# Final write-out of y_prompt: the last three tiles stored by indexed DMA that skips the rows owned by the held expert blocks

A Trainium2 kernel in raw Bass, reviewed for correctness before it was run.

## The reference

~~~python
import jax, jax.numpy as jnp
from jax import lax
import numpy as np
D_MODEL = 1024
BATCH = 1
SEQ = 1024
DEPTH = 1
DEC_BATCH = 8
DEC_SEQ = 1
PAST_LEN = 8192
PAGE_SIZE = 128
EPS = 1e-6
POOL_GROUPS = 4
POOL_IN = D_MODEL // 2
POOL_GC = POOL_IN // POOL_GROUPS
POOL_OUT_GC = D_MODEL // POOL_GROUPS
POOL_WINDOWS = (2, 4, 8, 16)
POOL_HIST = max(POOL_WINDOWS) - 1
RET_HEADS = 4
RET_DK = D_MODEL // 8
RET_DV = D_MODEL // RET_HEADS
RET_CHUNK = 128
ROPE_BASE = 10000.0
N_GROUPS = 4
EXPERTS_PER_GROUP = 8
N_EXPERTS = N_GROUPS * EXPERTS_PER_GROUP
TOP_K_EXPERT = 2
D_EXPERT = D_MODEL // 4
MOE_BLOCK = 128
QK_W = RET_HEADS * RET_DK
V_W = RET_HEADS * RET_DV
IN_SPLITS = (POOL_IN, POOL_IN + QK_W, POOL_IN + 2 * QK_W, POOL_IN + 2 * QK_W + V_W, POOL_IN + 2 * QK_W + V_W + D_MODEL)
IN_WIDTH = POOL_IN + 2 * QK_W + V_W + 2 * D_MODEL
kernel_name = 'hybrid_pool_retention_hmoe_step'
def rmsnorm(x, g):
    xf = x.astype(jnp.float32)
    inv = lax.rsqrt(jnp.mean(xf * xf, axis=-1, keepdims=True) + EPS)
    return (xf * inv * g.astype(jnp.float32)).astype(x.dtype)
def rotary(x, pos):
    half = x.shape[-1] // 2
    freqs = ROPE_BASE ** (-jnp.arange(half, dtype=jnp.float32) / half)
    ang = pos[:, None] * freqs[None, :]
    cos = jnp.cos(ang)[None, :, None, :]
    sin = jnp.sin(ang)[None, :, None, :]
    x1, x2 = x[..., :half], x[..., half:]
    return jnp.concatenate([x1 * cos - x2 * sin, x1 * sin + x2 * cos], axis=-1)
def pool_mixer(u, hist, hist_valid, w_pool, pool_scale):
    B, L, _ = u.shape
    full = jnp.concatenate([hist.astype(u.dtype), u], axis=1)
    valid = jnp.concatenate([hist_valid.astype(jnp.float32), jnp.ones((L,), jnp.float32)])
    cs = jnp.pad(jnp.cumsum(full.astype(jnp.float32), axis=1), ((0, 0), (1, 0), (0, 0)))
    cv = jnp.pad(jnp.cumsum(valid), (1, 0))
    hi = POOL_HIST + 1
    groups = []
    for g, w in enumerate(POOL_WINDOWS):
        sl = slice(g * POOL_GC, (g + 1) * POOL_GC)
        s = cs[:, hi:hi + L, sl] - cs[:, hi - w:hi - w + L, sl]
        n = cv[hi:hi + L] - cv[hi - w:hi - w + L]
        groups.append(s / n[None, :, None] - u[:, :, sl].astype(jnp.float32))
    pooled = jnp.stack(groups, axis=2)
    out = jnp.einsum('blgc,gcd->blgd', pooled, w_pool.astype(jnp.float32)).reshape(B, L, D_MODEL)
    out = out * pool_scale.astype(jnp.float32)
    new_hist = full[:, -POOL_HIST:]
    return out, new_hist
def retention(q, k, v, s0):
    B, L, H, _ = q.shape
    C = RET_CHUNK if L % RET_CHUNK == 0 else L
    n = L // C
    log_g = jnp.log(1.0 - jnp.exp2(-5.0 - jnp.arange(H, dtype=jnp.float32)))
    i = jnp.arange(C, dtype=jnp.float32)
    diff = i[:, None] - i[None, :]
    dmask = jnp.where(diff >= 0, jnp.exp(jnp.maximum(diff, 0.0)[None] * log_g[:, None, None]), 0.0)
    xi = jnp.exp((i[:, None] + 1.0) * log_g[None, :])
    zeta = jnp.exp((C - 1.0 - i)[:, None] * log_g[None, :])
    g_chunk = jnp.exp(C * log_g)
    def to_chunks(a):
        return jnp.moveaxis(a.reshape((B, n, C) + a.shape[2:]), 1, 0)
    def step(s, qkv):
        qc, kc, vc = qkv
        scores = jnp.einsum('bihk,bjhk->bhij', qc, kc) * dmask[None]
        o = (jnp.einsum('bhij,bjhv->bihv', scores, vc)
             + jnp.einsum('bihk,bhkv->bihv', qc, s) * xi[None, :, :, None])
        s = g_chunk[None, :, None, None] * s + jnp.einsum('bjhk,bjhv->bhkv', kc * zeta[None, :, :, None], vc)
        return s, o
    s_new, o = lax.scan(step, s0, (to_chunks(q), to_chunks(k), to_chunks(v)))
    o = jnp.moveaxis(o, 0, 1).reshape(B, L, H, v.shape[-1])
    return o, s_new
def head_group_norm(o, gain):
    B, L, H, DV = o.shape
    mu = jnp.mean(o, axis=-1, keepdims=True)
    var = jnp.mean(jnp.square(o - mu), axis=-1, keepdims=True)
    o = (o - mu) * lax.rsqrt(var + EPS)
    return o.reshape(B, L, H * DV) * gain.astype(jnp.float32)
def hier_moe(h, w_grp, w_exp, w1, w3, w2):
    T, D = h.shape
    logits_g = jnp.einsum('td,dg->tg', h, w_grp).astype(jnp.float32)
    p_grp = jax.nn.softmax(logits_g, axis=-1)
    g_idx = jnp.argmax(logits_g, axis=-1)
    p_g = jnp.take_along_axis(p_grp, g_idx[:, None], axis=1)[:, 0]
    logits_e = jnp.einsum('td,dge->tge', h, w_exp).astype(jnp.float32)
    le = jnp.take_along_axis(logits_e, g_idx[:, None, None], axis=1)[:, 0]
    top_v, top_i = lax.top_k(le, TOP_K_EXPERT)
    p_e = jax.nn.softmax(top_v, axis=-1)
    expert = g_idx[:, None] * EXPERTS_PER_GROUP + top_i
    weight = p_g[:, None] * p_e
    A = T * TOP_K_EXPERT
    a_exp = expert.reshape(A).astype(jnp.int32)
    a_w = weight.reshape(A)
    a_tok = jnp.repeat(jnp.arange(T, dtype=jnp.int32), TOP_K_EXPERT)
    order = jnp.argsort(a_exp)
    s_exp, s_tok, s_w = a_exp[order], a_tok[order], a_w[order]
    counts = jnp.bincount(a_exp, length=N_EXPERTS)
    padded = ((counts + MOE_BLOCK - 1) // MOE_BLOCK) * MOE_BLOCK
    pad_end = jnp.cumsum(padded)
    pad_start = pad_end - padded
    start = jnp.cumsum(counts) - counts
    slot = pad_start[s_exp] + (jnp.arange(A, dtype=jnp.int32) - start[s_exp])
    n_blocks = -(-A // MOE_BLOCK) + N_EXPERTS
    n_slots = n_blocks * MOE_BLOCK
    slot_tok = jnp.zeros((n_slots,), jnp.int32).at[slot].set(s_tok)
    slot_w = jnp.zeros((n_slots,), jnp.float32).at[slot].set(s_w)
    block_exp = jnp.minimum(jnp.searchsorted(pad_end, jnp.arange(n_blocks) * MOE_BLOCK, side='right'), N_EXPERTS - 1)
    def run_block(args):
        tok, w, e = args
        xb = h[tok]
        a = jax.nn.silu(xb @ w1[e]) * (xb @ w3[e])
        return ((a @ w2[e]).astype(jnp.float32) * w[:, None]).astype(h.dtype)
    out_blocks = lax.map(run_block, (slot_tok.reshape(n_blocks, MOE_BLOCK), slot_w.reshape(n_blocks, MOE_BLOCK), block_exp))
    return jax.ops.segment_sum(out_blocks.reshape(n_slots, D), slot_tok, num_segments=T)
def layer(x, pool_hist, pool_valid, ret_state, pos0, g_mix, w_in, w_pool, pool_scale, ret_gn, w_out, g_ffn, w_grp, w_exp, w1, w3, w2):
    B, L, _ = x.shape
    h = rmsnorm(x, g_mix)
    z = h @ w_in
    u, q, k, v, ga, gb = jnp.split(z, IN_SPLITS, axis=-1)
    pool_out, new_hist = pool_mixer(u, pool_hist, pool_valid, w_pool, pool_scale)
    pos = (pos0 + jnp.arange(L)).astype(jnp.float32)
    qf = rotary(q.astype(jnp.float32).reshape(B, L, RET_HEADS, RET_DK), pos)
    kf = rotary(k.astype(jnp.float32).reshape(B, L, RET_HEADS, RET_DK), pos) * (RET_DK ** -0.5)
    vf = v.astype(jnp.float32).reshape(B, L, RET_HEADS, RET_DV)
    ret, s_new = retention(qf, kf, vf, ret_state.astype(jnp.float32))
    ret_out = head_group_norm(ret, ret_gn)
    mixed = (jax.nn.sigmoid(ga.astype(jnp.float32)) * pool_out
             + jax.nn.sigmoid(gb.astype(jnp.float32)) * ret_out).astype(x.dtype)
    x = x + mixed @ w_out
    h2 = rmsnorm(x, g_ffn).reshape(B * L, D_MODEL)
    x = x + hier_moe(h2, w_grp, w_exp, w1, w3, w2).reshape(B, L, D_MODEL)
    return x, new_hist, s_new
def setup_inputs(seed: int = 0) -> dict:
    key = jax.random.key(seed)
    ks = jax.random.split(key, 18)
    def nrm(k, shape, scale):
        return jax.random.normal(k, shape, jnp.float32) * scale
    return {
        'x_prompt': nrm(ks[0], (BATCH, SEQ, D_MODEL), 1.0),
        'x_sample': nrm(ks[1], (DEC_BATCH, DEC_SEQ, D_MODEL), 1.0),
        'state_pool': nrm(ks[2], (DEPTH, DEC_BATCH, POOL_HIST, POOL_IN), 1.0),
        'state_ret': nrm(ks[3], (DEPTH, DEC_BATCH, RET_HEADS, RET_DK, RET_DV), 0.5),
        'g_mix': 1.0 + nrm(ks[4], (DEPTH, D_MODEL), 0.05),
        'w_in': nrm(ks[5], (DEPTH, D_MODEL, IN_WIDTH), D_MODEL ** -0.5),
        'w_pool': nrm(ks[6], (DEPTH, POOL_GROUPS, POOL_GC, POOL_OUT_GC), POOL_GC ** -0.5),
        'pool_scale': 1.0 + nrm(ks[7], (DEPTH, D_MODEL), 0.1),
        'ret_gn': 1.0 + nrm(ks[8], (DEPTH, D_MODEL), 0.05),
        'w_out': nrm(ks[9], (DEPTH, D_MODEL, D_MODEL), D_MODEL ** -0.5),
        'g_ffn': 1.0 + nrm(ks[10], (DEPTH, D_MODEL), 0.05),
        'w_grp': nrm(ks[11], (DEPTH, D_MODEL, N_GROUPS), D_MODEL ** -0.5),
        'w_exp': nrm(ks[12], (DEPTH, D_MODEL, N_GROUPS, EXPERTS_PER_GROUP), D_MODEL ** -0.5),
        'w1': nrm(ks[13], (DEPTH, N_EXPERTS, D_MODEL, D_EXPERT), D_MODEL ** -0.5),
        'w3': nrm(ks[14], (DEPTH, N_EXPERTS, D_MODEL, D_EXPERT), D_MODEL ** -0.5),
        'w2': nrm(ks[15], (DEPTH, N_EXPERTS, D_EXPERT, D_MODEL), D_EXPERT ** -0.5),
        'g_final': 1.0 + nrm(ks[16], (D_MODEL,), 0.05),
    }
def reference(x_prompt, x_sample, state_pool, state_ret, g_mix, w_in, w_pool, pool_scale, ret_gn, w_out, g_ffn, w_grp, w_exp, w1, w3, w2, g_final):
    bp = x_prompt.shape[0]
    yp, ys = x_prompt, x_sample
    pool_p, ret_p, pool_s, ret_s = [], [], [], []
    for l in range(DEPTH):
        params = (g_mix[l], w_in[l], w_pool[l], pool_scale[l], ret_gn[l], w_out[l], g_ffn[l], w_grp[l], w_exp[l], w1[l], w3[l], w2[l])
        yp, hp, sp = layer(yp, jnp.zeros((bp, POOL_HIST, POOL_IN), yp.dtype), jnp.zeros((POOL_HIST,), jnp.float32),
                           jnp.zeros((bp, RET_HEADS, RET_DK, RET_DV), jnp.float32), 0, *params)
        ys, hs, ss = layer(ys, state_pool[l], jnp.ones((POOL_HIST,), jnp.float32), state_ret[l], PAST_LEN, *params)
        pool_p.append(hp)
        ret_p.append(sp)
        pool_s.append(hs)
        ret_s.append(ss)
    y_prompt = rmsnorm(yp, g_final)
    y_sample = rmsnorm(ys, g_final)
    new_pool_prompt = jnp.stack(pool_p, axis=0)
    new_ret_prompt = jnp.stack(ret_p, axis=0)
    new_pool_sample = jnp.stack(pool_s, axis=0)
    new_ret_sample = jnp.stack(ret_s, axis=0)
    return (y_prompt, y_sample, new_pool_prompt, new_ret_prompt, new_pool_sample, new_ret_sample)
_drawn_inputs = setup_inputs
def setup_inputs(seed=0):
    import zlib
    import numpy as np
    out = dict(_drawn_inputs(seed))
    spreads = {}
    factors = {}
    for name, (base, spread) in spreads.items():
        noise = np.random.default_rng([zlib.crc32(name.encode()), seed]).standard_normal(out[name].shape)
        drawn = base * np.exp(spread * noise) if base else spread * noise
        out[name] = __import__('jax').numpy.asarray(drawn.astype(out[name].dtype))
    for name, factor in factors.items():
        out[name] = (out[name] * factor).astype(out[name].dtype)
    return out
~~~

## The kernel before

This version passed the check below.

Parts that the change does not touch are left out, as marked.

~~~python
from contextlib import ExitStack
import numpy as np
import concourse.bass as bass
from concourse import mybir
F32 = mybir.dt.float32
F32R = mybir.dt.float32r
BF16 = mybir.dt.bfloat16
I32 = mybir.dt.int32
U32 = mybir.dt.uint32
ALU = mybir.AluOpType
ACT = mybir.ActivationFunctionType
AX = mybir.AxisListType.X
P = 128
D = 1024
KT = D // P
SEQ, NB, NTOK = 1024, 8, 1032
NT = 9
CH = SEQ // P
TC = NTOK // 3
H = 4
DV = 256
EPS = 1e-6
HIST = 15
SPAN = HIST + SEQ + 16 * NB
LAST = NTOK - P
Q3 = 96
NE, EPG, FE = 32, 8, 256
SPILL = 16
HELD = 3
SR, SC = 8 * NB, D // 8
NBLK = NE + SPILL
SLOTS = 4
MAGIC = float(0x5F3759DF)
PAST = 8192
HCW = 2 * P + 16 + 8
HSTEP = 20
HS = 120 + HSTEP * KT
# ... lines 38 to 78 left out
IDENT, BEFORE, ONES, PLACE = 0, P, 2 * P, 3 * P
REV = 4 * P
THR = REV + 8
PAIR = THR + 8
LIVE = PAIR + 2 * NT
TILE = LIVE + 2 * NT
QMASK = TILE + 2 * NT
KMASK = QMASK + NB * 32
IOTA = KMASK + NB
MISC = IOTA + SPILL + 4
# ... lines 89 to 97 left out
class Steps:
    def __init__(self, eng, sem, carrier=None):
        self.eng, self.sem, self.carrier, self.base, self.n = eng, sem, carrier, 0, 0
    def do(self, ins):
        ins.then_inc(self.sem, 1)
        self.n += 1
        self.eng.wait_ge(self.sem, self.base + self.n)
        if self.carrier is not None:
            self.eng.sem_inc(self.carrier, 1)
# ... lines 107 to 115 left out
NEWTON = 5
# ... lines 117 to 124 left out
def step_kernel(nc, x_prompt, x_sample, state_pool, state_ret, g_mix, w_in, w_pool, pool_scale, ret_gn,
# ... lines 126 to 131 left out
    mixed_d = nc.dram_tensor("mixed_d", [NTOK, D], F32).ap()
    h2_d = nc.dram_tensor("h2_d", [NTOK, D], F32).ap()
    sum_d = nc.dram_tensor("sum_d", [NTOK, D], F32).ap()
    with ExitStack() as ctx:
        def sem(name):
            return ctx.enter_context(nc.semaphore(name))
        banks = [ctx.enter_context(nc.psum_tensor(f"bank{i}", [P, 512], F32)) for i in range(8)]
        base = -(-nc.sbuf_base // 32) * 32
        size = (nc.sbuf_top - base) // 32 * 32
        ctx.enter_context(nc.sbuf_tensor("arena", [P, size // 4], F32))
        whole = Region(nc, base, size)
        misc = whole.place("misc", [P, MISC], F32)
        small = whole.place("small", [P, 96], F32)
        bits = whole.place("bits", [P, 32], I32)
        at_hT = whole.at
        hT = [whole.place(n, [P, KT, NTOK], F32R) for n in ("hT_hi", "hT_lo")]
# ... lines 148 to 232 left out
        pair_w = rc.place("pair_w", [P, NT, 2], F32)
        idx_tok = rc.place("idx_tok", [P, NBLK], I32)
        idx_pair = rc.place("idx_pair", [P, NBLK], I32)
        spill = rc.place("spill", [P, 2 * SPILL + 1], I32)
        icol = [rc.place(f"icol{i}", [P, 1], I32) for i in range(2 * SLOTS)]
        slot_w = rc.place("slot_w", [P, NBLK], F32)
        w_split = rc.place("w_split", [P, 2 * NT, 3], F32)
        w_rest = rc.place("w_rest", [P, 2 * NT], F32)
        w_bf = nc.alloc_sbuf_tensor_at("w_bf", [P, 2 * NT], BF16, offset=rc.at)
        rc.at += -(-2 * NT * 2 // 32) * 32
        chosen = rc.place("chosen", [P, 2 * NT, NE], F32)
        pos = rc.place("pos", [P, 2 * NT], F32)
        both_b = nc.alloc_sbuf_tensor_at("both_b", [P, NT, NE], BF16, offset=rc.at)
# ... lines 246 to 264 left out
        ov_t8 = rs_.place("ov_t8", [P, 2 * NT, 8], F32)
        ov_vec = rs_.place("ov_vec", [P, 8, NBLK], F32)
        ov_hot = nc.alloc_sbuf_tensor_at("ov_hot", [P, 2 * NT, P], BF16, offset=rs_.at)
        rs_.at += 2 * NT * P * 2
        ov_planes = nc.alloc_sbuf_tensor_at("ov_planes", [P, 2 * NT, 6 * SPILL], BF16, offset=rs_.at)
        rs_.at += 2 * NT * 6 * SPILL * 2
        assert rs_.at <= rs_.end
        rr = Region(nc, at_rest, at_hT + 2 * KT * NTOK * 4 - at_rest)
        w13_hi = rr.place("w13_hi", [P, KT, 2, FE], F32R)
        w2_hi = rr.place("w2_hi", [P, 4, 512], F32R)
        rx = Region(nc, at_small, whole.end - at_small)
        xg = [(rx if i < SLOTS - 1 else ry).place(f"xg{i}", [P, D], F32) for i in range(SLOTS)]
        w2_hi_end = ry.place("w2_hi_end", [P, 4, 512], F32R)
        yb = [rx.place(f"y{i}", [P, D], F32) for i in range(2)]
        xT = [[rx.place(f"xT_{n}{i}", [P, KT, P], F32R) for n in ("hi", "lo")] for i in range(2)]
        aT = [[rx.place(f"aT_{n}{i}", [P, 2, P], F32R) for n in ("hi", "lo")] for i in range(2)]
        sig = [rx.place(f"sig{i}", [P, FE], F32) for i in range(2)]
        aa = [rx.place(f"a{i}", [P, FE], F32) for i in range(2)]
        assert rx.at <= rc.where["vec"], (rx.at, rc.where["vec"])
        w_planes = nc.alloc_sbuf_tensor_at("w_planes", [P, 2 * NT, 3, NE], BF16, offset=rx.where["y1"])
        gfin_b = rc.place("gfin_b", [P, D], F32)
        junk_f = rc.place("junk_f", [P, D], F32)
        no_row = rc.place("no_row", [P, 1], I32)
        most = rc.place("most", [P, 1], F32)
        idx_sample = rc.place("idx_sample", [P, HELD], I32)
        idx_past = rc.place("idx_past", [P, HELD], I32)
        assert rc.at <= whole.end
        fin = nc.alloc_sbuf_tensor_at("fin", [P, NT, D], F32, offset=at_W)
        assert at_W + NT * D * 4 <= rm.where["w2_1"]
        same_row = misc[0:SR, BEFORE:BEFORE + SR].rearrange("p (r i) -> p r i", i=8)
        row_of = misc[0:SR, BEFORE + SR:BEFORE + SR + NB]
        at_s = at_W + CH * D * 4
        fin_s = nc.alloc_sbuf_tensor_at("fin_s", [SR, SC], F32, offset=at_s)
        gfin_s = nc.alloc_sbuf_tensor_at("gfin_s", [SR, SC], F32, offset=at_s + 4 * SC)
        SS, MS, RS = 0, 9, 18
        TX = 36
        STAT, MEAN, VAR, GUESS, HALF, TMP, NOW, GCOL, EPSC, GFCOL = 48, 54, 55, 56, 57, 58, 60, 72, 80, 84
        LOGIT, TABLE, TOTAL = 0, 128, 320
        GROUP = 3 * P
        FIRST = [(j, tc) for tc in range(3) for j in range(3)]
        def group_cols(g):
            return slice(g * GROUP, min((g + 1) * GROUP, NTOK))
        def root_of_means(act, a, b):
            return act.activation(small[:, MS + a:MS + b], small[:, SS + a:SS + b], ACT.Sqrt,
                                  bias=small[:, EPSC:EPSC + 1])
        def turned(g, k):
            return banks[2 + (KT * g + k) % 6]
        ident = misc[:, IDENT:IDENT + P]
        HC0 = 2 * P + 16
        def head_tab(a, n):
# ... lines 315 to 339 left out
        sum_out = [sem(f"sum_out{i}") for i in range(2)]
        y_out, z_out = sem("y_out"), sem("z_out")
        mix_out = [sem(f"mixed_out{i}") for i in range(2)]
        by_pe = {n: sem(n) for n in (
# ... lines 344 to 351 left out
        by_dve = {n: sem(n) for n in (
# ... lines 353 to 355 left out
            "hot_done", "routed", "spill_known", "spill_hot", "spill_built", "up_lo", "down_lo", "xT_lo_ev", "a_done", "aT_lo_ev", "slot_w",
            "y_done", "z_done", "rows_known")}
        by_pool = {n: sem(n) for n in (
            "sgn_done", "sum_done", "icol_done",
            "parts_ready")}
        by_sp = {n: sem(n) for n in ("head_stored",)}
        S = {**by_pe, **by_act, **by_dve, **by_pool, **by_sp}
# ... lines 363 to 385 left out
        def slot_count(h, q):
            return 16 * (6 * h + q // 3 + 1 - 5 * (0 if isinstance(h, int) and h == 0 else 1))
        def first_raw(q):
            return raw[q] if q < 3 else raw_more[q - 3]
# ... lines 390 to 396 left out
        FIRST_PIECES = [*range(6), *range(14, 18), *range(6, 14)]
        def first_at(q):
            return FIRST_PIECES.index(q)
        def is_first(t, n):
            return isinstance(t, int) and t < n
        def row_tile(buf, t):
            return buf[:, t, :] if isinstance(t, int) else buf[:, bass.ds(t, 1), :].rearrange("p a n -> p (a n)")
# ... lines 404 to 437 left out
        ROUND = 2 * SLOTS
        ROUNDS = (NE - 1) // ROUND
        def blocks(eng, step):
            for s in range(ROUND):
                step(s, s, 0)
            with eng.Fori(1, ROUNDS) as g:
                for s in range(ROUND):
                    step(ROUND * g + s, s, g)
            for s in range(NE - ROUND * ROUNDS):
                step(ROUND * ROUNDS + s, s, ROUNDS)
        def uses(s, g):
            return 2 * g + s // SLOTS + 1
        def expert_of(s, g):
            return 8 * (s % 4) + 2 * g + s // 4
        def sums_before(eng, s, g):
            eng.wait_ge(sum_out[s % 2], 16 * (ROUND // 2 * g + s // 2))
        MAIN_USES = [len(range(s, NE, SLOTS)) for s in range(SLOTS)]
        UPS, DOWNS = KT // 2, 2
# ... lines 456 to 458 left out
        def is_end(b):
            return isinstance(b, int) and b == NE - 1
        SUMS = [16 * len(range(i, NE - HELD, 2)) for i in range(2)]
        def high_of_down(b):
# ... lines 463 to 465 left out
        def down_piece(b, s, q):
            at = (slice(None), slice(None), slice(q * 512, (q + 1) * 512))
            return w2t[s][at], high_of_down(b)[:, 2 * q:2 * q + 2, :], w2_lo[s][at]
        def spill_count(eng):
            eng.wait_ge(S["spill_known"], after(1))
            return eng.value_load(spill[0:1, 2 * SPILL:2 * SPILL + 1], min_val=0, max_val=SPILL)
        def spilled(eng, step, build=None, end=None, many=None):
            with eng.If((spill_count(eng) if many is None else many) > 0):
                if build is not None:
                    build()
                eng.wait_ge(S["spill_built"], after(1))
                with eng.Fori(0, SPILL) as i:
                    live = eng.value_load(spill[0:1, bass.ds(i, 1)], min_val=0, max_val=1)
                    with eng.If(live > 0):
                        step(NE + i, i)
                    eng.nop()
                if end is not None:
                    end()
                eng.nop()
        SQ2, SQ3, ROOT2, ROOT3 = NT + 1, 2 * NT + 1, 5, 5 + NT
        SUMMED = tuple(("tile", t) for t in range(CH))
        ROWS_OF_BLOCK = tuple(("block", b) for b in range(NE - HELD, NE))
        ORDER = (*SUMMED, *ROWS_OF_BLOCK, ("samples", 0))
        SAMPLES = len(ORDER) - 1
        NORM_GROUPS = ((0, 3), (3, 5), (5, 8), (8, len(ORDER)))
        SSF, MSF, RSF, TXF = 0, 12, 24, 36
        GAINS = 16 * (1 + NB)
        def tile_of(n):
            kind, i = ORDER[n]
            return fin[:, i, :] if kind == "tile" else fin_s[:, :] if kind == "samples" else xg[i % SLOTS][:, :]
        def gain_of(n):
            return gfin_s[:, :] if n == SAMPLES else gfin_b[:, :]
        def rows_of(n):
            return slice(0, SR if n == SAMPLES else P)
        def norm_col(at, n):
            return small[rows_of(n), at + n:at + n + 1]
        def in_parts(rows):
            return rows.rearrange("r (i c) -> (r i) c", c=SC)
        def columns(t):
            return P if t < CH else 32
        def load_mixed(sp, t):
            s = t % 2
            if t >= 2:
                sp.wait_ge(S["ct_mm"], after(2 * (t - 1)))
            sp.wait_ge(mix_out[s], 16 * ((5 - s) * (H - 1) + 1) + 16 * (t // 2))
            if t == CH:
                sp.dma_start(mi[s][0:NB, :], mixed_d[SEQ:NTOK, :]).then_inc(mi_in[s], 16)
            else:
                sp.dma_start(mi[s][:, :], mixed_d[t * P:(t + 1) * P, :]).then_inc(mi_in[s], 16)
# ... lines 515 to 548 left out
        def stage_c_sp(sp):
# ... lines 550 to 553 left out
            def weights(b, s, g):
                if is_first(b, 2):
                    sp.wait_ge(S["wo_used"], after(b + 1))
                elif is_first(b, 3):
                    sp.wait_ge(S["w_mm"], after(NT))
                    sp.wait_ge(xg_in[0], 16)
                elif is_first(b, 4):
                    sp.wait_ge(S["h2_done"], after(NT))
                    sp.wait_ge(x2_out, 16 * (NT + 1))
                else:
                    sp.wait_ge(S["up_used"], after(KT * (b - SLOTS + 1)))
                    if not isinstance(b, int):
                        carried(sp, "sp")
                up_weights(sp, expert_of(s, g), s % SLOTS)
                if is_first(b, 1):
                    return
                if not is_first(b, SLOTS + 1):
                    sp.wait_ge(S["down_used"], after(4 * (b - SLOTS)))
                    if not isinstance(b, int):
                        carried(sp, "sp")
                down_weights(sp, expert_of((s - 1) % ROUND, g - (s == 0)), (s - 1) % SLOTS)
            sp.dma_start(gfin_b[:, :], g_final.unsqueeze(0).to_broadcast([P, D])).then_inc(gains_in, 16)
            blocks(sp, weights)
            sp.wait_ge(S["down_used"], after(4 * (NE - SLOTS)))
            down_weights(sp, expert_of((NE - 1) % ROUND, ROUNDS), (NE - 1) % SLOTS)
            def more(b, i):
                sp.wait_ge(S["down_used"], after(4 * b))
                carried(sp, "sp")
                e = sp.value_load(spill[0:1, bass.ds(i + SPILL, 1)], min_val=0, max_val=NE - 1)
                up_weights(sp, e, 0)
                down_weights(sp, e, 0)
            def tiles_landed():
                for t in range(CH):
                    sp.wait_ge(rows_in[t], 32)
            def tiles_again():
                sp.wait_ge(S["parts_ready"], after(1))
                sp.wait_ge(gains_in, GAINS)
                for t in range(CH):
                    sp.dma_start(fin[:, t, :], sum_d[t * P:(t + 1) * P, :]).then_inc(gains_in, 16)
            for i in range(2):
                sp.wait_ge(sum_out[i], SUMS[i])
            for t in range(CH):
                sp.dma_start(fin[:, t, :], sum_d[t * P:(t + 1) * P, :]).then_inc(rows_in[t], 16)
            for r in range(NB):
                sp.dma_start(gfin_s[8 * r:8 * r + 8, :], g_final.rearrange("(i c) -> i c", c=SC)).then_inc(gains_in, 16)
            spilled(sp, more, tiles_landed, tiles_again)
            sp.wait_ge(z_out, 16 * HELD)
            sp.dma_start(fin_s[:, :], in_parts(sum_d[SEQ:NTOK, :])).then_inc(rows_in[CH], 16)
            for t in range(CH):
                sp.wait_ge(S["y_done"], after(t + 1))
                sp.dma_start(y_prompt[0, t * P:(t + 1) * P, :], fin[:, t, :]).then_inc(y_out, 16)
            sp.wait_ge(y_out, 16 * CH)
            sp.wait_ge(S["y_done"], after(SAMPLES + 1))
            sp.dma_start(in_parts(y_sample.rearrange("b o d -> (b o) d")), fin_s[:, :]).then_inc(y_out, 16)
            sp.wait_ge(y_out, 16 * (CH + 1))
            sp.wait_ge(z_out, 16 * 2 * HELD)
        def turned_mixed(t, b):
            return banks[5 if t == 0 and b == 1 else b][:, :]
        def high_mixed(act, t):
            s = t % 2
            for b in range(2):
                act.wait_ge(S["ct_mm"], after(2 * t + b + 1))
                act.wait_ge(S["w_mm"], after(t - 1))
                act.activation(mT[s][0][:, 4 * b:4 * b + 4, :].rearrange("p k n -> p (k n)"), turned_mixed(t, b),
                               ACT.Copy).then_inc(S["m_hi"], 1)
        def stage_c_act(act):
            def x2_first_half(t):
                act.wait_ge(S["t2_mm"], after(2 * t + 1))
                act.wait_ge(S["l_mm"], after(t - 1))
                if t == 0:
                    act.wait_ge(S["sgn_done"], after(9 * H))
                m = columns(t)
                act.activation(h2T[t % 2][:, 0:4, 0:m], banks[6][:, 0:4 * m].rearrange("p (k n) -> p k n", k=4), ACT.Copy)\
                    .then_inc(S["h2a_ev"], 1)
            def mean(t):
                act.wait_ge(S["x2_done"], after(2 * t + 2))
                act.wait_ge(S["sq_done"], after(SQ2 + t))
                act.activation(junk_c[:, :], x2[:, t, :], ACT.Square, scale=D ** -0.5,
                               accum_out=small[:, SS + t:SS + t + 1]).then_inc(S["sq_done"], 1)
                act.wait_ge(S["sq_done"], after(SQ2 + t + 1))
# ... lines 634 to 643 left out
            def up_high(b, s, g, q):
                if q == 0:
                    act.wait_ge(w13_in[s % SLOTS], 32 * uses(s, g))
                if not is_first(b, 1):
                    act.wait_ge(S["up_used"], after(KT * (b - 1) + 2 * q + 2))
                whole_w, hi, _ = up_piece(s % SLOTS, q)
# ... lines 650 to 673 left out
            def y_out_of_psum(b, s2):
                if is_first(b, 1):
                    act.wait_ge(S["slot_w"], after(1))
                act.wait_ge(S["down_used"], after(4 * (b + 1)))
# ... lines 678 to 682 left out
            def y_stored(b, s, g):
                if not is_first(b, 2):
                    sums_before(act, s, g)
            def step_m(b, s, g):
# ... lines 687 to 697 left out
                for q in range(3, UPS):
                    up_high(b + 1, s + 1, g, q)
                if not is_first(b, 1):
                    y_stored(b - 1, s - 1, g)
                    y_out_of_psum(b - 1, (s - 1) % 2)
# ... lines 703 to 714 left out
            def held_read():
                act.wait_ge(S["z_done"], after(HELD))
                act.sem_inc(S["y_ev"], 4)
            def more(b, i):
# ... lines 719 to 733 left out
            spilled(act, more, held_read, tiles_reloaded)
            for n, (kind, i) in enumerate(ORDER):
                if kind == "tile":
                    act.wait_ge(rows_in[i], 32)
                elif kind == "block":
                    act.wait_ge(S["z_done"], after(i - (NE - HELD) + 1))
                else:
                    act.wait_ge(rows_in[CH], 48)
# ... lines 742 to 752 left out
        def three(pe, out, lhs, rhs, first, last):
            pe.matmul(out, lhs[0], rhs[0], start=first, stop=False)
            pe.matmul(out, lhs[0], rhs[1], start=False, stop=False)
            return pe.matmul(out, lhs[1], rhs[0], start=False, stop=last)
        def mixed_over(pe, t):
            s = t % 2
# ... lines 759 to 988 left out
        def stage_c_dve(dve, front, finish_samples, finish_samples_rest):
# ... lines 990 to 1089 left out
            for t in range(1, NT):
# ... lines 1091 to 1095 left out
                if t == 1:
                    finish_samples_rest()
                    dve.wait_ge(S["on_ready"], after(9 * H))
                    dve.wait_ge(S["sum_done"], after(9 * H))
                    dve.wait_ge(S["head_stored"], after(H))
                    dve.tensor_copy(count_b[:, :, :].rearrange("p a n -> p (a n)"), misc[:, BEFORE:BEFORE + 2 * P])
# ... lines 1102 to 1215 left out
            def same_rows():
                st.do(dve.tensor_reduce(row_of, misc[0:SR, IDENT:IDENT + SR].rearrange("p (r i) -> p r i", i=8),
                                        AX, ALU.add))
                dve.tensor_copy(same_row, row_of.unsqueeze(2).to_broadcast([SR, NB, 8])).then_inc(S["rows_known"], 1)
# ... lines 1220 to 1225 left out
            def whole_rows():
                for b in range(NE - HELD, NE):
                    rows = xg[b % SLOTS]
                    dve.wait_ge(xg_in[b % SLOTS], 16 * (MAIN_USES[b % SLOTS] + 1))
# ... lines 1230 to 1241 left out
            def spill_list():
# ... lines 1243 to 1246 left out
                st.do(dve.tensor_reduce(ov, ov_wide[:, :, :], AX, ALU.add))
                st.do(dve.tensor_tensor_scan(ovend, misc[:, ONES:ONES + NE], ov, 0.0, ALU.mult, ALU.add))
                st.do(dve.tensor_tensor(ovstart, ovend, ov, ALU.subtract))
                st.do(dve.tensor_tensor(ov_t8[:, :, :], along(pos[:, :], 8), thr.unsqueeze(1).to_broadcast([P, 2 * NT, 8]),
# ... lines 1251 to 1253 left out
                st.do(dve.tensor_tensor(ov_hot[:, :, :], place.unsqueeze(1).to_broadcast([P, 2 * NT, P]), along(rem, P),
                                        ALU.is_equal))
                st.do(dve.tensor_tensor(ov_tmp[:, :, :], chosen[:, :, :], ovstart.unsqueeze(1).to_broadcast([P, 2 * NT, NE]),
                                        ALU.mult))
                st.do(dve.tensor_reduce(blk, ov_tmp[:, :, :], AX, ALU.add))
# ... lines 1259 to 1262 left out
                st.do(dve.tensor_tensor(hot, iota[:, 1:SPILL + 1].unsqueeze(1).to_broadcast([P, 2 * NT, SPILL]),
                                        along(blk, SPILL), ALU.is_equal))
                st.do(dve.tensor_tensor(ov_planes[:, :, SPILL:2 * SPILL], hot, along(misc[:, PAIR:PAIR + 2 * NT], SPILL),
                                        ALU.mult))
                for i in range(3):
                    st.do(dve.tensor_tensor(ov_planes[:, :, (3 + i) * SPILL:(4 + i) * SPILL], hot,
                                            along(w_split[:, :, i], SPILL), ALU.mult))
                dve.tensor_tensor(ov_planes[:, :, 2 * SPILL:3 * SPILL], hot, along(misc[:, TILE:TILE + 2 * NT], SPILL),
                                  ALU.mult).then_inc(S["spill_hot"], 1)
                st.do(dve.tensor_tensor(ov_w[:, :, :], ovend.unsqueeze(1).to_broadcast([P, SPILL, NE]),
# ... lines 1273 to 1300 left out
            def scale_rows(n):
                dve.scalar_tensor_tensor(out=tile_of(n), in0=tile_of(n), scalar=norm_col(RSF, n), in1=gain_of(n),
                                         op0=ALU.mult, op1=ALU.mult).then_inc(S["y_done"], 1)
            dve.wait_ge(gains_in, GAINS)
            for g, (a, b) in enumerate(NORM_GROUPS):
                do(rsqrt_columns(steps, dve, *mean_root(g)))
                if a == CH:
                    dve.wait_ge(z_out, 16 * HELD)
                for n in range(a, b):
                    scale_rows(n)
        def stage_c_pool(pool):
            last_row = pool.alloc_register("last_row")
            pool.reg_mov(last_row, NTOK - 1)
            last_prompt = pool.alloc_register("last_prompt")
            pool.reg_mov(last_prompt, SEQ - 1)
            for t in range(NT):
                s = t % 2
                pool.wait_ge(S["h2_done"], after(t + 1))
                if t == 2:
                    pool.memset(no_row[:, :], 2 * NTOK).then_inc(S["icol_done"], 1)
                    pool.wait_ge(S["icol_done"], after(1))
                    carried(pool, "pool")
                    pool.indirect_dma_start(
                        out=junk_f[:, :], out_offset=None, in_=x_p,
                        in_offset=bass.IndirectOffsetOnAxis(ap=no_row[:, :], axis=0),
                        bounds_check=SEQ - 1, oob_is_err=False).then_inc(x2_out, 16)
                if t == CH:
                    pool.dma_start(h2_d[SEQ:NTOK, :], h2[s][0:NB, :]).then_inc(h2_out[s], 16)
# ... lines 1329 to 1336 left out
            def gather(b, slot, used, index):
                if not is_first(b, SLOTS):
                    pool.wait_ge(xg_in[slot], 16 * (used - 1))
                    carried(pool, "pool")
                    pool.wait_ge(S["xt2_mm"], after(2 * (b - SLOTS + 1)))
                    carried(pool, "pool")
                elif is_first(b, SLOTS) and slot == SLOTS - 1:
                    pool.wait_ge(x2_out, 16 * (NT + 1))
                if is_first(b, SLOTS):
                    index = idx_tok[:, b:b + 1]
                else:
                    pool.tensor_copy(index, idx_tok[:, bass.ds(b, 1)]).then_inc(S["icol_done"], 1)
                    pool.wait_ge(S["icol_done"], after(b - SLOTS + 2))
                    carried(pool, "pool")
                pool.indirect_dma_start(
                    out=xg[slot][:, :], out_offset=None, in_=h2_d,
                    in_offset=bass.IndirectOffsetOnAxis(ap=index, axis=0),
                    bounds_check=last_row, oob_is_err=False).then_inc(xg_in[slot], 16)
            def scatter(b, s, g, index):
                s2 = s % 2
                if is_first(b, 1):
                    pool.wait_ge(x2_out, 16 * (NT + 1))
                elif not is_first(b, 2) and g is not None:
                    sums_before(pool, s, g)
                    carried(pool, "pool")
                pool.wait_ge(S["y_ev"], after(2 * b + 2))
                carried(pool, "pool")
                if is_first(b, SLOTS):
                    index = idx_tok[:, b:b + 1]
                pool.indirect_dma_start(
                    out=sum_d, out_offset=bass.IndirectOffsetOnAxis(ap=index, axis=0),
                    in_=yb[s2][:, :], in_offset=None,
                    bounds_check=last_row, oob_is_err=False, compute_op=ALU.add).then_inc(sum_out[s2], 16)
            def step_m(b, s, g):
                gather(b, s % SLOTS, uses(s, g), icol[s][:, :])
                if not is_first(b, SLOTS):
                    scatter(b - SLOTS, s - SLOTS, g, icol[(s - SLOTS) % ROUND][:, :])
            blocks(pool, step_m)
            for b in range(NE - SLOTS, NE - HELD):
                scatter(b, b - ROUND * ROUNDS, ROUNDS, icol[b % ROUND][:, :])
            def indexed(rows):
                return bass.IndirectOffsetOnAxis(ap=rows, axis=0)
            for i in range(2):
                pool.wait_ge(sum_out[i], SUMS[i])
            for b in range(NE - HELD, NE):
                pool.wait_ge(xg_in[b % SLOTS], 16 * MAIN_USES[b % SLOTS])
                pool.wait_ge(S["xt2_mm"], after(2 * b + 2))
                pool.indirect_dma_start(out=xg[b % SLOTS][:, :], out_offset=None, in_=sum_d,
                                        in_offset=indexed(idx_tok[:, b:b + 1]),
                                        bounds_check=last_row, oob_is_err=False).then_inc(xg_in[b % SLOTS], 16)
            for t in range(CH):
                pool.wait_ge(rows_in[t], 32)
            pool.wait_ge(S["rows_known"], after(1))
            for i, b in enumerate(range(NE - HELD, NE)):
                pool.wait_ge(S["z_done"], after(i + 1))
                pool.indirect_dma_start(out=sum_d, out_offset=indexed(idx_sample[:, i:i + 1]),
                                        in_=xg[b % SLOTS][:, :], in_offset=None,
                                        bounds_check=last_row, oob_is_err=False).then_inc(z_out, 16)
            def rows_before():
                pool.wait_ge(z_out, 16 * HELD)
                for b in range(NE - HELD, NE):
                    pool.indirect_dma_start(out=sum_d, out_offset=indexed(idx_tok[:, b:b + 1]),
                                            in_=xg[b % SLOTS][:, :], in_offset=None,
                                            bounds_check=last_row, oob_is_err=False).then_inc(h2_out[0], 16)
                pool.wait_ge(h2_out[0], 16 * (5 + HELD))
            def more(b, i):
                pool.wait_ge(S["xt2_mm"], after(2 * b))
                carried(pool, "pool")
                pool.wait_ge(sum_out[0], SUMS[0] + 16 * (b - NE))
                carried(pool, "pool")
                gather(b, 0, MAIN_USES[0] + i + 1, icol[0][:, :])
                scatter(b, 0, None, icol[0][:, :])
                pool.wait_ge(sum_out[0], SUMS[0] + 16 * (b - NE + 1))
                carried(pool, "pool")
            def spill_sums():
                pool.sem_inc(S["parts_ready"], 1)
                pool.wait_ge(gains_in, GAINS + 16 * CH)
                pool.memset(idx_tok[:, NE - HELD:NE], 2 * NTOK).then_inc(S["parts_ready"], 1)
                pool.wait_ge(S["parts_ready"], after(2))
            spilled(pool, more, rows_before, spill_sums)
            pool.wait_ge(y_out, 16 * CH)
            for n, (kind, b) in enumerate(ORDER):
                if kind == "block":
                    pool.wait_ge(S["y_done"], after(n + 1))
                    pool.indirect_dma_start(out=y_prompt[0], out_offset=indexed(idx_tok[:, b:b + 1]),
                                            in_=xg[b % SLOTS][:, :], in_offset=None,
                                            bounds_check=last_prompt, oob_is_err=False).then_inc(z_out, 16)
        @block.sync
        def _(sp):
            begin(sp, by_sp)
            first_tile(sp, 0)
            first_tile(sp, 2)
            first_load(sp, 0)
            first_load(sp, 1)
            first_tile(sp, 3)
            first_load(sp, 2)
            first_load(sp, 3)
            first_tile(sp, 4)
            first_tile(sp, 5)
            first_load(sp, 4)
            first_load(sp, 5)
            first_tile(sp, 6)
            first_tile(sp, 7)
            sp.dma_start(xall[0:P - NB, CH, :], x_p[LAST:SEQ, :]).then_inc(rows_in[CH], 16)
            sp.dma_start(xall[P - NB:P, CH, :], x_s).then_inc(rows_in[CH], 16)
            sp.dma_start(cs[:, :, :], c_cs).then_inc(turns_in, 16)
            sp.dma_start(misc[:, P:MISC], c_misc[:, P:MISC]).then_inc(heads_in, 16)
            sp.wait_ge(S["xt_mm"], after(2 * KT))
            for j in (2, 0, 1):
# ... lines 1446 to 1497 left out
            def head(h, first, last):
                if first:
                    pool_loads(h, True)
                else:
                    def pieces(i):
                        for q in range(6 + 3 * i, 9 + 3 * i):
                            load_piece(sp, q, h, 18 * h + q)
                        if i == 3:
                            pool_loads(h, False)
                    tail(h - 1, pieces)
                if not last:
# ... lines 1509 to 1521 left out
                sp.dma_start(pool_s[0, :, HIST - 1:HIST, bass.ds(h * P, P)].rearrange("b a c -> (b a) c"),
                             uout[15:P:16, 1, :]).then_inc(u_out, 16)
            head(0, True, False)
            with sp.Fori(1, H - 1) as h:
                head(h, False, False)
            head(H - 1, False, True)
            tail(H - 1, lambda i: first_loads_c(sp, i))
            sp.wait_ge(fixed_out, 16)
            stage_c_sp(sp)
        def round_piece(act, q, h, n):
            if isinstance(h, int) and h == 0 and q >= 6:
                act.wait_ge(wvg_in[(q - 6) // 4], 16)
                if q == 14:
# ... lines 1535 to 1539 left out
                return
            first = isinstance(h, int) and h == 0
            if first:
                act.wait_ge(first_raw_in(q), 16)
# ... lines 1544 to 1676 left out
        def _(pe):
# ... lines 1678 to 1759 left out
            def head(h, first):
# ... lines 1761 to 1835 left out
                def attend(c):
# ... lines 1837 to 1842 left out
                    else:
                        three(pe, banks[6][:, DV:2 * DV], [line_hi[:, at], line_lo[:, at]],
                              [wp_hi[:, :], wp_lo[:, :]], True, True)
                    pe.wait_ge(S["scm_done"], after(8 * h + c + 1 + (c == 0 and h == H - 1)))
                    pe.wait_ge(S["v_ev"], after(9 * h + c + 1))
                    values = [vb[s][:, :], v_lo[:, :]]
# ... lines 1849 to 1877 left out
            stage_c_pe(pe, lambda n: attend_samples(H - 1, n))
        def low_piece(dve, q, first=False):
            _, (hi, lo), (k, w) = piece(q, 0)
            src = first_raw(q) if first else raw[q % 3]
# ... lines 1882 to 1888 left out
        def _(dve):
# ... lines 1890 to 1949 left out
            def finish(h, c):
# ... lines 1951 to 1956 left out
                dve.wait_ge(S["sig_done"], after(9 * h + c + 1))
                dve.wait_ge(S["sum_done"], after(9 * h + c))
                bank = banks[6] if c < CH else sample_bank(h)
                o = bank[r, 0:DV]
# ... lines 1961 to 2171 left out
        def _(pool):
            pool.dma_start(misc[:, 0:P], c_misc[:, 0:P]).then_inc(const_in, 16)
            pool.dma_start(gmix[0:KT, :], g_mix[0].rearrange("(k p) -> k p", p=P)).then_inc(const_in, 16)
            begin(pool, by_pool)
            def head(h):
                pool.wait_ge(misc_in, 80 * h + 80)
                carried(pool, "pool")
                for c in range(NT + 1):
# ... lines 2180 to 2191 left out
                    if c1 >= 2:
                        pool.wait_ge(mix_out[s], 16 * ((5 - s) * h + (c1 - 2) // 2 + 1))
                        carried(pool, "pool")
                    pool.tensor_tensor(mixed[s][:, :], onorm[:, :], pgate[:, :], ALU.add).then_inc(S["sum_done"], 1)
                    pool.wait_ge(S["sum_done"], after(9 * h + c1 + 1))
                    carried(pool, "pool")
                    if c1 < CH:
# ... lines 2199 to 2208 left out
_INS = ['x_prompt', 'x_sample', 'state_pool', 'state_ret', 'g_mix', 'w_in', 'w_pool', 'pool_scale', 'ret_gn',
        'w_out', 'g_ffn', 'w_grp', 'w_exp', 'w1', 'w3', 'w2', 'g_final']
_OUTS = [(1, SEQ, D), (NB, 1, D), (1, 1, HIST, 512), (1, 1, H, P, DV), (1, NB, HIST, 512), (1, NB, H, P, DV)]
def kernel(**inputs):
# ... lines 2213 to 2222 left out
    for name, a in arrays.items():
        args.append(nc.dram_tensor(name, a.shape, _mybir.dt.from_np(a.dtype), kind="ExternalInput").ap())
    for i, shape in enumerate(_OUTS):
        args.append(nc.dram_tensor(f"out_{i}_dram", shape, _mybir.dt.float32, kind="ExternalOutput").ap())
# ... lines 2227 to 2230 left out
~~~

## The change

The last three expert blocks (`HELD`) finish their own rows of `y_prompt`, so until now their scatters had to wait until all eight plain tile stores had landed. The change stores only tiles 0 to 4 (`PLAIN = 5`) with plain DMAs. Tiles 5 to 7 go out from the Pool queue through a row index `row_kept`, in which every row that a held block owns is pushed out of bounds by 4096. Those tiles and the held blocks then write disjoint rows and need no order between them, which shortens the tail. If experts spill, `row_kept` falls back to the plain row numbers.

~~~diff
--- before.py
+++ after.py
@@ -285,8 +285,13 @@
         gfin_b = rc.place("gfin_b", [P, D], F32)
         junk_f = rc.place("junk_f", [P, D], F32)
         no_row = rc.place("no_row", [P, 1], I32)
         most = rc.place("most", [P, 1], F32)
+        held = rc.place("held", [P, 2 * NT], F32)
+        held_rows = rc.place("held_rows", [P, NT], F32)
+        row_in = rc.place("row_in", [P, 1], F32)
+        row_kept = rc.place("row_kept", [P, NT], I32)
+        row_plain = rc.place("row_plain", [P, NT], F32)
         idx_sample = rc.place("idx_sample", [P, HELD], I32)
         idx_past = rc.place("idx_past", [P, HELD], I32)
         assert rc.at <= whole.end
         fin = nc.alloc_sbuf_tensor_at("fin", [P, NT, D], F32, offset=at_W)
@@ -486,8 +491,9 @@
         SUMMED = tuple(("tile", t) for t in range(CH))
         ROWS_OF_BLOCK = tuple(("block", b) for b in range(NE - HELD, NE))
         ORDER = (*SUMMED, *ROWS_OF_BLOCK, ("samples", 0))
         SAMPLES = len(ORDER) - 1
+        PLAIN = 5
         NORM_GROUPS = ((0, 3), (3, 5), (5, 8), (8, len(ORDER)))
         SSF, MSF, RSF, TXF = 0, 12, 24, 36
         GAINS = 16 * (1 + NB)
         def tile_of(n):
@@ -598,16 +604,16 @@
                 sp.dma_start(gfin_s[8 * r:8 * r + 8, :], g_final.rearrange("(i c) -> i c", c=SC)).then_inc(gains_in, 16)
             spilled(sp, more, tiles_landed, tiles_again)
             sp.wait_ge(z_out, 16 * HELD)
             sp.dma_start(fin_s[:, :], in_parts(sum_d[SEQ:NTOK, :])).then_inc(rows_in[CH], 16)
-            for t in range(CH):
+            for t in range(PLAIN):
                 sp.wait_ge(S["y_done"], after(t + 1))
                 sp.dma_start(y_prompt[0, t * P:(t + 1) * P, :], fin[:, t, :]).then_inc(y_out, 16)
-            sp.wait_ge(y_out, 16 * CH)
+            sp.wait_ge(y_out, 16 * PLAIN)
             sp.wait_ge(S["y_done"], after(SAMPLES + 1))
             sp.dma_start(in_parts(y_sample.rearrange("b o d -> (b o) d")), fin_s[:, :]).then_inc(y_out, 16)
-            sp.wait_ge(y_out, 16 * (CH + 1))
-            sp.wait_ge(z_out, 16 * 2 * HELD)
+            sp.wait_ge(y_out, 16 * (PLAIN + 1))
+            sp.wait_ge(z_out, 16 * (2 * HELD + CH - PLAIN))
         def turned_mixed(t, b):
             return banks[5 if t == 0 and b == 1 else b][:, :]
         def high_mixed(act, t):
             s = t % 2
@@ -1366,9 +1372,25 @@
                 pool.indirect_dma_start(
                     out=sum_d, out_offset=bass.IndirectOffsetOnAxis(ap=index, axis=0),
                     in_=yb[s2][:, :], in_offset=None,
                     bounds_check=last_row, oob_is_err=False, compute_op=ALU.add).then_inc(sum_out[s2], 16)
+            kept = Steps(pool, S["sum_done"])
+            kept.base = after(9 * H)
+            def rows_kept():
+                e = [expert_of(b % ROUND, ROUNDS) for b in range(NE - HELD, NE)]
+                kept.do(pool.tensor_tensor(held[:, :], chosen[:, :, e[0]], chosen[:, :, e[1]], ALU.add))
+                for i in e[2:]:
+                    kept.do(pool.tensor_tensor(held[:, :], held[:, :], chosen[:, :, i], ALU.add))
+                kept.do(pool.tensor_scalar(row_in[:, :], misc[:, PAIR:PAIR + 1], 0.5, None, ALU.mult))
+                kept.do(pool.tensor_scalar(row_plain[:, :], misc[:, TILE:TILE + 2 * NT:2], float(P), row_in[:, 0:1],
+                                           ALU.mult, ALU.add))
+                kept.do(pool.tensor_tensor(held_rows[:, :], held[:, 0:2 * NT:2], held[:, 1:2 * NT:2], ALU.add))
+                kept.do(pool.tensor_scalar(held_rows[:, :], held_rows[:, :], 4096.0, None, ALU.mult))
+                kept.do(pool.tensor_tensor(held_rows[:, :], held_rows[:, :], row_plain[:, :], ALU.add))
+                kept.do(pool.tensor_copy(row_kept[:, :], held_rows[:, :]))
             def step_m(b, s, g):
+                if is_first(b, 6) and b == 5:
+                    rows_kept()
                 gather(b, s % SLOTS, uses(s, g), icol[s][:, :])
                 if not is_first(b, SLOTS):
                     scatter(b - SLOTS, s - SLOTS, g, icol[(s - SLOTS) % ROUND][:, :])
             blocks(pool, step_m)
@@ -1411,13 +1433,19 @@
             def spill_sums():
                 pool.sem_inc(S["parts_ready"], 1)
                 pool.wait_ge(gains_in, GAINS + 16 * CH)
                 pool.memset(idx_tok[:, NE - HELD:NE], 2 * NTOK).then_inc(S["parts_ready"], 1)
-                pool.wait_ge(S["parts_ready"], after(2))
+                pool.tensor_copy(row_kept[:, :], row_plain[:, :]).then_inc(S["parts_ready"], 1)
+                pool.wait_ge(S["parts_ready"], after(3))
             spilled(pool, more, rows_before, spill_sums)
-            pool.wait_ge(y_out, 16 * CH)
             for n, (kind, b) in enumerate(ORDER):
+                if kind == "tile" and b >= PLAIN:
+                    pool.wait_ge(S["y_done"], after(n + 1))
+                    pool.indirect_dma_start(out=y_prompt[0], out_offset=indexed(row_kept[:, b:b + 1]),
+                                            in_=fin[:, b, :], in_offset=None,
+                                            bounds_check=last_prompt, oob_is_err=False).then_inc(z_out, 16)
                 if kind == "block":
+                    pool.wait_ge(y_out, 16 * PLAIN)
                     pool.wait_ge(S["y_done"], after(n + 1))
                     pool.indirect_dma_start(out=y_prompt[0], out_offset=indexed(idx_tok[:, b:b + 1]),
                                             in_=xg[b % SLOTS][:, :], in_offset=None,
                                             bounds_check=last_prompt, oob_is_err=False).then_inc(z_out, 16)
~~~

## The check

The check is the build for the chip, then a run in the instruction-level simulator with its race detector on. The run must end, and the outputs must be finite and agree with the reference within bounds. The ways it can end:

A. it passes
B. a data race: two accesses to the same memory (SBUF, PSUM or DRAM) that nothing orders, a PSUM bank conflict among them
C. a semaphore race: a wait that different increments can meet, or an increment or clear that is not ordered with a wait and can change what the wait sees
D. deadlock or hang: instructions wait on each other for ever, whether the build finds the cycle, the simulator stops, or the run times out
E. NaN or inf turns up in an output or on the way
F. wrong values: finite, but they differ from the reference by more than the check allows
G. a read of memory that was never written or still holds another tile's data, or an access out of bounds
H. the build refuses the kernel: no space, an operand or instruction that the hardware rules do not allow, or a check of the builder such as low-precision accumulation
I. the chip stops the program with an error

## The review, before the run

**Index construction.** `expert_of(5..7, 3)` gives experts 15, 23 and 31, which lie in three different groups, so a token is held at most once. `held_rows` is then 0 or 1, and adding 4096 takes a row past `SEQ - 1`, where `oob_is_err=False` drops it. `row_plain` is `TILE*128 + PAIR/2`, which equals 128t + p if `PAIR` is 2p + j and `TILE` is t. The bf16 planes built from these columns suit that reading, but the tables are not shown. `chosen` must be in expert order rather than block order. The spill list hands its expert number straight to `up_weights`, which agrees.

**`rows_kept` on Pool.** It runs once, because `is_first(b, 6) and b == 5` is true only in the unrolled first round. Its eight dependent steps each wait through `kept.do`. `sum_done` stands at `after(36)` and rises to `after(44)`. The DVE wait `after(9 * H)` lies at t == 1, before routing, so the extra increments cannot disturb it. `chosen` is already needed for `idx_tok`, so Pool should be ordered after it.

**Space.** The new buffers take about 320 bytes per partition under `assert rc.at <= whole.end`. This is probably fine.

**Spill path.** `parts_ready` now counts three increments (sem_inc, memset, copy), and the wait is `after(3)`. SP still uses `after(1)`. This is consistent.

**Totals.** `y_out` takes 5 stores and then the sample store, so 80 and 96. `z_out` takes 3 sample scatters, 3 tiles and 3 blocks, so 144 = 16·(6 + 8 − 5). No wait lacks increments.

**`fin` reuse.** Each tile scatter waits `y_done` for its own tile, and nothing rewrites `fin` afterwards.

**`y_prompt` rows.** Tile scatters 5 to 7 may be in flight with SP's stores of tiles 0 to 4 and with the block scatters. The actual rows are disjoint. A detector that takes an indirect destination as the whole tensor would object, and Pool's wait on `rows_in[0..7]` before the sample scatter hints a little at that.

**`z_out`, the place that deserves the least trust.** Two engines wait for the three sample scatters with the value 48. SP uses `sp.wait_ge(z_out, 16 * HELD)` before loading `fin_s` from `sum_d`. DVE uses `if a == CH: dve.wait_ge(z_out, 16 * HELD)` before scaling `xg` in place.

In the old version nothing else could raise `z_out` before those waits were met. Pool first did `pool.wait_ge(y_out, 16 * CH)`, and SP issues those stores only after its own `z_out` wait. The block scatters also need `y_done` of n = 8 or later, which DVE gives after its wait.

Now tile 5 needs only `y_done` at `after(6)`. That comes from group (5, 8), which DVE scales before reaching the `a == CH` wait. Its inputs are `rows_in[5..7]`, loaded before SP's `z_out` wait. Pool itself waits on `z_out` only inside the spill branch. The moved `y_out` wait sits under `kind == "block"`, after the tile scatters.

So up to six DMAs with 16 increments each can be outstanding on one semaphore while a wait for 48 is pending. Two sample scatters plus tile 5 make 48 while the third sample scatter still reads `xg` and has not written `sum_d`. The Trainium skill's page "DMA: Bandwidth & Descriptors" warns of exactly this: increments of DMAs in flight on a shared semaphore add up, and an intermediate count does not say whose data landed. Being on one Pool queue does not order completions.

Elsewhere the code avoids this shape. SP waits `y_out` for all plain stores before reusing it for `y_sample`, and waits `gains_in` for `GAINS` before adding more.

In time the sample scatters probably finish first, so values would likely come out right. A race detector judges order, not timing. A wait on `z_out` ≥ 48 in Pool before the tile scatters, or a separate semaphore for them, would close it.

Chances: A 0.19, B 0.13, C 0.56, D 0.01, E 0.01, F 0.04, G 0.02, H 0.03, I 0.01.
Forecast: C

## The result

The version failed with a semaphore race.

~~~text
SemaphoreRace: Pool (I-14365) increments semaphore 155:z_out from 48 to 64 and is not ordered after SP (I-1161)'s wait for it >= 48, which can be met by Pool (I-14257) (incremented it to 16), Pool (I-14259) (incremented it to 32), Pool (I-14261) (incremented it to 48) and also by Pool (I-14259) (incremented it to 32), Pool (I-14261) (incremented it to 48) and this update: on hardware the wait may pass after either.
~~~

## The repair

A later version passed the same check. Against the failing version:

~~~diff
--- before.py
+++ after.py
@@ -1431,18 +1431,19 @@
                 pool.wait_ge(sum_out[0], SUMS[0] + 16 * (b - NE + 1))
                 carried(pool, "pool")
             def spill_sums():
                 pool.sem_inc(S["parts_ready"], 1)
                 pool.wait_ge(gains_in, GAINS + 16 * CH)
                 pool.memset(idx_tok[:, NE - HELD:NE], 2 * NTOK).then_inc(S["parts_ready"], 1)
                 pool.tensor_copy(row_kept[:, :], row_plain[:, :]).then_inc(S["parts_ready"], 1)
                 pool.wait_ge(S["parts_ready"], after(3))
             spilled(pool, more, rows_before, spill_sums)
+            pool.wait_ge(rows_in[CH], 48)
             for n, (kind, b) in enumerate(ORDER):
                 if kind == "tile" and b >= PLAIN:
                     pool.wait_ge(S["y_done"], after(n + 1))
                     pool.indirect_dma_start(out=y_prompt[0], out_offset=indexed(row_kept[:, b:b + 1]),
                                             in_=fin[:, b, :], in_offset=None,
                                             bounds_check=last_prompt, oob_is_err=False).then_inc(z_out, 16)
                 if kind == "block":
                     pool.wait_ge(y_out, 16 * PLAIN)
                     pool.wait_ge(S["y_done"], after(n + 1))
~~~

## Why

**The fault.** Semaphore `z_out` first counts the three sample scatters on the Pool queue, so it reaches 48. Outside the spill branch, two of the printed waits read that count. SP has `sp.wait_ge(z_out, 16 * HELD)` before it loads `fin_s` from `sum_d[SEQ:NTOK, :]`. DVE has `if a == CH: dve.wait_ge(z_out, 16 * HELD)` before it scales the held blocks' `xg` in place. The change adds three more users of the same semaphore: the scatters of tiles 5 to 7, each ending in `.then_inc(z_out, 16)`.

**Why the old version was ordered.** Pool first ran `pool.wait_ge(y_out, 16 * CH)`. SP issues the `y_out` stores after its own `z_out` wait, so every later increment on Pool followed that wait. For DVE, the first block scatter needs `y_done` of n = 8, which DVE gives only after its wait.

**Why the new version is not.** The `y_out` wait moved under `if kind == "block":`, so it no longer stands ahead of the tile scatters. The wait printed directly ahead of tile 5's scatter is `S["y_done"], after(n + 1)` with n = 5. DVE gives that in group (5, 8), before its own `z_out` wait, and it does not depend on SP passing its wait. Pool's `z_out` wait in `rows_before` lies inside the spill branch.

**The message.** In code order the `z_out` increments are the three sample scatters and then tile 5. I-14257, I-14259 and I-14261 are therefore the sample scatters, and I-14365, "from 48 to 64", is tile 5. I-1161 is SP's wait for 48. That wait is met by the three sample scatters. It is also met by the last two of them plus tile 5, which again make 3 · 16 = 48, with the first scatter still in flight.

**The repair.** The only changed line is `pool.wait_ge(rows_in[CH], 48)` before the final loop. In the lines printed, `rows_in[CH]` gets 32 from the two initial `xall` loads and the last 16 from SP's `fin_s` load. SP issues that load after its `z_out` wait. Once Pool passes, all three sample scatters have landed and SP's wait is behind it.

DVE's wait may still be pending when tile 5 increments. By then all three sample increments are already counted, so it can no longer be met without them. The repair is a real ordering and not a way of quieting the checker. Its price is that tiles 5 to 7 cannot leave until the `fin_s` load has landed.

The index arithmetic in `rows_kept`, the `parts_ready` counts and SP's closing totals are unchanged by the repair and had no part in this failure.

**Not settled.** The tool names only SP's wait. Whether it would have reported DVE's wait next is not shown. A Pool wait on `z_out` for 48 at the same place, or a separate semaphore for the tile scatters with SP's closing wait split to match, should also serve (not run).

## On a chip

It could do harm: if some DMA engines post their increments for tile 5 before others have posted theirs for a sample scatter, the count can reach 48 early. SP could then load stale sample rows into `fin_s`, and DVE could scale `xg` while a scatter still reads it. This rests on the code and on the Trainium skill's page "DMA: Bandwidth & Descriptors", which says that a DMA's 16 increments come from engines that finish independently and that in-flight DMAs on one semaphore can fill each other's count. How likely this timing is on a chip is not shown.

## The review in hindsight

The review was right in letter and in place. The deciding step was to ask what had kept other increments away from the two `z_out` waits in the old version, and to find that the removed `pool.wait_ge(y_out, 16 * CH)` had done it. It then traced the new condition on tile 5, `y_done` at `after(6)`, back through DVE and found nothing that passes through SP's wait.

Its arithmetic, "Two sample scatters plus tile 5 make 48", has the form of the tool's second set of increments, though the review left out the third sample scatter and the tool's set leaves out the first. It also separated the tile scatters from the block scatters, which the moved `y_out` wait still covers.

It offered a Pool wait on `z_out` or a separate semaphore as a cure. The repair that passed instead waits for the `fin_s` load, which gives the needed order through SP. The doubt about overlapping `y_prompt` rows was not borne out: the repaired version lets tile and block scatters overlap in the same way and passed.

## What to carry to other kernels

When a change removes or moves a wait, list every semaphore whose later increments it held back, not only the buffer it seems to protect. When new DMAs are put on a semaphore that already has intermediate waits, check for each such wait whether a new increment can stand in for one of the intended ones. Ordering the new DMAs after the intended ones have completed, or counting them on another semaphore, cures it. Correct final totals and a shared issuing queue do not make an intermediate count safe.
